# A change to a kernel

A Trainium2 kernel in raw Bass. Each change is traced through the code before it is run; then its result is given, and at the end why.

## The inputs

From the reference program:

~~~python
D_MODEL = 1024
BATCH = 1
SEQ = 256
DEPTH = 2
DEC_BATCH = 1
DEC_SEQ = 32
PAST_LEN = 128
CHUNK = 64
Q_BLOCK = 128
HEAD_DIM = 64
ROPE_THETA = 10000.0
N_HEADS_A = 4
N_KV_A = 2
WINDOW_A = 128
N_HEADS_B = 4
N_IDX_HEADS = 4
IDX_DIM = 64
TOPK_MAX = 256
N_HEADS_C = 4
N_HEADS_D = 4
Q_LORA = 256
KV_LORA = 128
NOPE_DIM = 64
ROPE_DIM = 32
V_DIM_D = 64
D_MIX = (N_HEADS_A + N_HEADS_B + N_HEADS_C) * HEAD_DIM + N_HEADS_D * V_DIM_D
D_FF = 2816
DN_ALPHA = (2 * DEPTH) ** 0.25
DN_BETA = (8 * DEPTH) ** -0.25
LN_EPS = 1e-5
RMS_EPS = 1e-6
IN_SPLITS = (
    N_HEADS_A * HEAD_DIM, N_KV_A * HEAD_DIM, N_KV_A * HEAD_DIM,
    N_HEADS_B * HEAD_DIM, HEAD_DIM, HEAD_DIM,
    N_IDX_HEADS * IDX_DIM, IDX_DIM, N_IDX_HEADS,
    N_HEADS_C * HEAD_DIM, N_HEADS_C * HEAD_DIM, N_HEADS_C * HEAD_DIM,
    Q_LORA, KV_LORA, ROPE_DIM,
)
D_IN = sum(IN_SPLITS)
kernel_name = 'hybrid_streaming_encoder_step'
_drawn_inputs = setup_inputs
def setup_inputs(seed: int = 0) -> dict:
    key = jax.random.key(seed)
    ks = jax.random.split(key, 24)
    def nrm(k, shape, scale):
        return jax.random.normal(k, shape, jnp.float32) * scale
    win = min(WINDOW_A, PAST_LEN)
    return {
        'x_prompt': nrm(ks[0], (BATCH, SEQ, D_MODEL), 1.0),
        'x_sample': nrm(ks[1], (DEC_BATCH, DEC_SEQ, D_MODEL), 1.0),
        'cache_a_k': nrm(ks[2], (DEPTH, DEC_BATCH, win, N_KV_A, HEAD_DIM), 1.0),
        'cache_a_v': nrm(ks[3], (DEPTH, DEC_BATCH, win, N_KV_A, HEAD_DIM), 1.0),
        'cache_b_k': nrm(ks[4], (DEPTH, DEC_BATCH, PAST_LEN, HEAD_DIM), 1.0),
        'cache_b_v': nrm(ks[5], (DEPTH, DEC_BATCH, PAST_LEN, HEAD_DIM), 1.0),
        'cache_b_kidx': nrm(ks[6], (DEPTH, DEC_BATCH, PAST_LEN, IDX_DIM), 1.0),
        'cache_c_k': nrm(ks[7], (DEPTH, DEC_BATCH, PAST_LEN, N_HEADS_C, HEAD_DIM), 1.0),
        'cache_c_v': nrm(ks[8], (DEPTH, DEC_BATCH, PAST_LEN, N_HEADS_C, HEAD_DIM), 1.0),
        'cache_d_ckv': nrm(ks[9], (DEPTH, DEC_BATCH, PAST_LEN, KV_LORA), 1.0),
        'cache_d_krope': nrm(ks[10], (DEPTH, DEC_BATCH, PAST_LEN, ROPE_DIM), 1.0),
        'ln_g': 1.0 + nrm(ks[11], (DEPTH, 3, D_MODEL), 0.02),
        'ln_b': nrm(ks[12], (DEPTH, 3, D_MODEL), 0.02),
        'ffn_gate': nrm(ks[13], (DEPTH, 2, D_MODEL, D_FF), D_MODEL ** -0.5),
        'ffn_up': nrm(ks[14], (DEPTH, 2, D_MODEL, D_FF), D_MODEL ** -0.5),
        'ffn_down': nrm(ks[15], (DEPTH, 2, D_FF, D_MODEL), DN_BETA * D_FF ** -0.5),
        'w_in': nrm(ks[16], (DEPTH, D_MODEL, D_IN), D_MODEL ** -0.5),
        'attn_sinks': nrm(ks[17], (DEPTH, N_HEADS_A), 0.5),
        'g_cq': 1.0 + nrm(ks[18], (DEPTH, Q_LORA), 0.02),
        'g_ckv': 1.0 + nrm(ks[19], (DEPTH, KV_LORA), 0.02),
        'w_uq': nrm(ks[20], (DEPTH, Q_LORA, N_HEADS_D * (NOPE_DIM + ROPE_DIM)), Q_LORA ** -0.5),
        'w_ukv': nrm(ks[21], (DEPTH, KV_LORA, N_HEADS_D * (NOPE_DIM + V_DIM_D)), KV_LORA ** -0.5),
        'w_o': nrm(ks[22], (DEPTH, D_MIX, D_MODEL), DN_BETA * D_MIX ** -0.5),
    }
def setup_inputs(seed=0):
    import zlib
    import numpy as np
    out = dict(_drawn_inputs(seed))
    spreads = {}
    factors = {'cache_c_k': 4.801,
     'cache_d_krope': 3.36,
     'attn_sinks': 54.134,
     'g_cq': 8.0,
     'g_ckv': 2.867}
    for name, (base, spread) in spreads.items():
        noise = np.random.default_rng([zlib.crc32(name.encode()), seed]).standard_normal(out[name].shape)
        drawn = base * np.exp(spread * noise) if base else spread * noise
        out[name] = __import__('jax').numpy.asarray(drawn.astype(out[name].dtype))
    for name, factor in factors.items():
        out[name] = (out[name] * factor).astype(out[name].dtype)
    return out
~~~

## The kernel

This version passes the check below. Parts that the changes do not touch are left out, as marked.

~~~python
from contextlib import ExitStack
import concourse.bass as bass
from concourse import mybir
ALU = mybir.AluOpType
ACT = mybir.ActivationFunctionType
F32 = mybir.dt.float32
F32R = mybir.dt.float32r
BF16 = mybir.dt.bfloat16
AX_X = mybir.AxisListType.X
P = 128
DEPTH = 2
D_MODEL, D_FF = 1024, 2816
SEQ, DEC, PAST = 256, 32, 128
TOK = SEQ + DEC
KEYS = TOK + PAST
SKEYS = PAST + DEC
KD = D_MODEL // P
KF = D_FF // P
HD = 64
Q_LORA, KV_LORA, ROPE_D = 256, 128, 32
# ... lines 21 to 28 left out
GU_CHUNKS = KF
DOWN_SPLIT = (8, 8, 6)
DOWN_CHUNKS = 4 * len(DOWN_SPLIT)
FFN_CHUNKS = GU_CHUNKS + DOWN_CHUNKS
TM_CHUNKS, FM_CHUNKS = 2, 9
MIX_CHUNKS = TM_CHUNKS + FM_CHUNKS + 1
WO_CHUNKS = 4
FFN0_AT, MIX_AT = 0, FFN_CHUNKS
WO_AT = MIX_AT + MIX_CHUNKS
FFN1_AT = WO_AT + WO_CHUNKS
LAYER_CHUNKS = FFN1_AT + FFN_CHUNKS
# ... lines 40 to 49 stand in the diff
def fm_chunk(local):
    return local - MIX_AT - (TM_CHUNKS if local >= TM_AT else 0)
def chunk_width(local):
    for at in (FFN0_AT, FFN1_AT):
        if at + GU_CHUNKS <= local < at + FFN_CHUNKS:
            return DOWN_SPLIT[(local - at - GU_CHUNKS) % 3] * 256
    if TM_AT <= local < TM_AT + TM_CHUNKS:
# ... lines 57 to 72 left out
T_BANK = ((4, 5, 2, 3), (0, 1, 4, 5), (0, 1, 4, 5))
# ... lines 74 to 82 left out
def encoder_program(nc, weights, x_in, ln_gb, rms_g, sinks, k_cache, v_cache, tables, mats, masks, kr_tables,
                    out_y, out_k, out_ka, out_v, out_vs, out_va):
    ctx = ExitStack()
    with ctx:
        at = [16512]
        def sb(name, shape, dt=F32, offset=None):
            size = 2 if dt == BF16 else 4
            n = size
            for d in shape[1:]:
                n *= d
            n = (n + 31) // 32 * 32
            if offset is None:
                offset = at[0]
                at[0] += n
            return nc.alloc_sbuf_tensor_at(name, shape, dt, offset=offset), offset + n
        raw, _ = sb("raw", [P, NRAW, CH])
        w_high, _ = sb("w_high", [P, NSPLIT, CH], F32R)
        w_low, _ = sb("w_low", [P, NSPLIT, CH], F32R)
        hT, _ = sb("hT", [P, KD, TOK])
        x_high, _ = sb("x_high", [P, KD, TOK], F32R)
        x_low, _ = sb("x_low", [P, KD, TOK], F32R)
        z_at = at[0]
        z, _ = sb("z", [P, KD, TOK])
# ... lines 106 to 108 left out
        tab, _ = sb("tab", [P, 2, 2, TOK])
        mat, _ = sb("mat", [P, 6, P])
        kr_tab, _ = sb("kr_tab", [P, 2, 3, 16])
        msk, _ = sb("msk", [P, 1024], BF16)
        gb, _ = sb("gb", [P, DEPTH, 3, 2, KD])
        rg, _ = sb("rg", [P, DEPTH, 3])
        snk, _ = sb("snk", [P, DEPTH, 9])
        eps, _ = sb("eps", [P, 1])
        c_z, _ = sb("c_z", [P, 4, 448], offset=at[0])
        oc_high, e = sb("oc_high", [P, 2, TOK], F32R, offset=at[0])
        oc_low, _ = sb("oc_low", [P, 2, TOK], F32R, offset=e)
        zsq, _ = sb("zsq", [P, 2, TOK])
        zsum, _ = sb("zsum", [P, 2, TOK])
        zsqsum, _ = sb("zsqsum", [P, 2, TOK])
        rstd, _ = sb("rstd", [P, TOK])
        msq, _ = sb("msq", [P, TOK])
        var, _ = sb("var", [P, TOK])
        qs, _ = sb("qs", [P, 2, P])
        phase_at = at[0]
        hid_high, e = sb("hid_high", [P, KF, TOK], F32R, offset=phase_at)
# ... lines 129 to 134 stand in the diff
        kn, e = sb("kn", [P, 2, KEYS], offset=e)
        qn, e = sb("qn", [P, 2, TOK], offset=e)
        qd_rot, e = sb("qd_rot", [P, TOK], offset=e)
        cq_x, e = sb("cq_x", [P, 2, TOK], offset=e)
        relu_l, e = sb("relu_l", [P, 1024], offset=e)
        cq_high, e = sb("cq_high", [P, 2, TOK], F32R, offset=e)
        cq_low, e = sb("cq_low", [P, 2, TOK], F32R, offset=e)
        ckv_high, e = sb("ckv_high", [P, KEYS], F32R, offset=e)
# ... lines 143 to 158 left out
        ps = ctx.enter_context(nc.psum_tensor("ps", [P, 8, 512], F32))
        swap_r, swap_a, ident, ones, minus_later, minus_ones = (mat[:, i, :] for i in range(6))
# ... lines 161 to 165 left out
        m_blk0, m_a1, m_c1 = msk[:, 0:128], msk[:, 128:384], msk[:, 384:640]
        m_strict, id_bf = msk[:, 640:896], msk[:, 896:1024]
        rep_bf, _ = sb("rep_bf", [32, P], BF16, offset=max(ends))
        def sem(name):
            return ctx.enter_context(nc.semaphore(name))
# ... lines 171 to 174 left out
        raw_landed = [sem(f"raw_landed{i}") for i in range(NRAW)]
# ... lines 176 to 178 left out
        low_ready = sem("low_ready")
        chunk_used = sem("chunk_used")
        x_high_ready, x_low_ready = sem("x_high_ready"), sem("x_low_ready")
        h_ready = sem("h_ready")
        silu_ready, gated_ready = sem("silu_ready"), sem("gated_ready")
        hid_high_ready, hid_low_ready = sem("hid_high_ready"), sem("hid_low_ready")
        tile6_ready = sem("tile6_ready")
        z_ready = sem("z_ready")
        zsq_ready = sem("zsq_ready")
# ... lines 188 to 193 stand in the diff
        values_copied = sem("values_copied")
        half_ready, proj_copied = sem("half_ready"), sem("proj_copied")
        swapped = sem("swapped")
# ... lines 197 to 215 left out
        wo_ready = sem("wo_ready")
# ... lines 217 to 222 left out
        def gate_bank(t):
            return (0, 6, 4)[t % 3]
        def down_bank(q):
            return (6, 4)[q % 2]
# ... lines 227 to 234 stand in the diff
            return 16 * (c // NRAW + (c % NRAW > 0))
        def hidden(tensor, t, m):
            if isinstance(m, int):
                return tensor[:, t, :]
            return tensor[:, bass.ds(TURN * m + t, 1), :].rearrange("p o n -> p (o n)")
# ... lines 240 to 246 left out
        def chunk(local):
            n = chunk_width(local)
            return raw[:, local % NRAW, 0:n], w_high[:, local % NSPLIT, 0:n], w_low[:, local % NSPLIT, 0:n]
        block = ctx.enter_context(nc.Block())
        @block.sync
        def _(sp):
            def load(l, local, m):
                c = l * LAYER_CHUNKS + local
                n = chunk_width(local)
                src = weights[l, local, :, 0:n] if isinstance(m, int) else \
                    weights[l, bass.ds(TURN * m + local, 1), :, 0:n].rearrange("o p n -> (o p) n")
                if c >= NRAW:
                    sp.wait_ge(low_ready, TURN * m + (c - NRAW + 1))
                sp.dma_start(raw[:, local % NRAW, 0:n], src).then_inc(raw_landed[c % NRAW], 16)
            for pair in range(4):
                sp.dma_start(first_part(raw[:, 0, :], pair), first_part(weights[0, 0], pair)).then_inc(first_landed[pair], 16)
                sp.dma_start(hT[:, 2 * pair:2 * pair + 2, :], x_in[:, 2 * pair:2 * pair + 2, :]).then_inc(x_landed[pair], 16)
# ... lines 264 to 270 stand in the diff
                        local += TURNS * TURN
                    else:
                        load(l, local, 0)
                        local += 1
            for pair in range(4):
                sp.wait_ge(h_ready, KD * (3 * DEPTH - 1) + 2 * pair + 2)
# ... lines 277 to 279 left out
        def _(pool):
# ... lines 281 to 286 left out
            def link(ins):
                links[0] += 1
                ins.then_inc(pool_link, 1)
                pool.wait_ge(pool_link, links[0])
            def square_sums(n):
                for q in (1, 2):
                    pool.wait_ge(zsq_ready, 5 * n + q + 1)
                    if n % 3 == 1 and q == 2:
                        pool.tensor_tensor(zsqsum[:, :, :], zsqsum[:, :, :], squares(n, q), ALU.add).then_inc(zsqsum_ready, 1)
                        return
                    pool.tensor_tensor(zsqsum[:, :, :], zsqsum[:, :, :], squares(n, q), ALU.add).then_inc(zsq_added, 1)
# ... lines 298 to 300 left out
                pool.tensor_tensor(zsqsum[:, 0, :], zsqsum[:, 0, :], zsq[:, 0, :], ALU.add).then_inc(zsqsum_ready, 1)
            def low(l, local):
                c = l * LAYER_CHUNKS + local
                r, wh, wl = chunk(local)
                pool.wait_ge(low_ready, c)
                pool.wait_ge(high_ready, c + 1)
                for i in range(4):
                    n = slice(512 * i, 512 * i + 512)
                    ins = pool.tensor_tensor(wl[:, n], r[:, n], wh[:, n].bitcast(F32), ALU.subtract)
                ins.then_inc(low_ready, 1)
            for l in range(DEPTH):
                square_sums(3 * l)
                pool.wait_ge(chunk_used, l * LAYER_CHUNKS + FFN_CHUNKS)
# ... lines 314 to 339 left out
        def _(pe):
            links = [0]
            def link(mm):
                links[0] += 1
                mm.then_inc(pe_link, 1)
                pe.wait_ge(pe_link, links[0])
            def three(out, wh, wl, xh, xl, first, last):
                pe.matmul(out, wh, xh, start=first, stop=False, skip_group_check=True)
                pe.matmul(out, wh, xl, start=False, stop=False, skip_group_check=True)
                return pe.matmul(out, wl, xh, start=False, stop=last, skip_group_check=True)
            def ffn(l, i):
                f, base = 2 * l + i, (FFN0_AT, FFN1_AT)[i]
                event = 3 * l + (0, 2)[i]
                def gate_up(t, k, m=0):
                    _, wh, wl = (a.rearrange("p (g k n) -> p g k n", g=2, k=KD) for a in chunk(base + t))
                    if l == i == t == 0:
                        if k < 6:
                            pe.wait_ge(first_low, k // 2 + 1)
                        else:
# ... lines 359 to 365 stand in the diff
                                   x_high[:, k, :], x_low[:, k, :], k == 0, k == KD - 1)
                    if k == KD - 1:
                        mm.then_inc(chunk_used, 1)
# ... lines 369 to 380 stand in the diff
                            pe.matmul(out, wl[:, g, k, :], x_high[:, k, :], start=False, stop=False, skip_group_check=True)
                            both.append((out, wh[:, g, k, :], g))
                    pe.wait_ge(x_low_ready, KD * event + k + 1)
                    for out, wh, g in both:
                        mm = pe.matmul(out, wh, x_low[:, k, :], start=False, stop=(k == KD - 1), skip_group_check=True)
                        if k == KD - 1 and g == 1:
                            mm.then_inc(chunk_used, 1)
                if event == 0:
# ... lines 389 to 406 stand in the diff
                        pe.wait_ge(z_ready, 5 * event + q - 1)
                    tile = 0
                    for third, n in enumerate(DOWN_SPLIT):
                        local = base + GU_CHUNKS + 3 * q + third
                        _, wh, wl = (a.rearrange("p (f n) -> p f n", f=n) for a in chunk(local))
                        pe.wait_ge(low_ready, l * LAYER_CHUNKS + local + 1)
# ... lines 413 to 415 left out
                        for j, d in order:
                            if q == 0 and d == 0:
                                pe.wait_ge(hid_low_ready, f * KF + tile + j + 1)
                            mm = three(ps[:, down_bank(q) + d, 0:TOK], wh[:, j, d * P:(d + 1) * P],
                                       wl[:, j, d * P:(d + 1) * P], hid_high[:, tile + j, :], hid_low[:, tile + j, :],
                                       tile + j == 0, tile + j == KF - 1)
                            if q == 3 and third == 2 and d == 0 and j == n - 1:
                                mm.then_inc(tile6_ready, 1)
                        tile += n
                        mm.then_inc(chunk_used, 1)
                stats_most(event)
# ... lines 427 to 447 stand in the diff
                mean, square = stat_banks(n)
                pe.wait_ge(z_ready, 5 * (n + 1))
# ... lines 450 to 458 stand in the diff
                    mm = pe.matmul(ps[:, bank + j, 0:TOK], swap_a, rope_x[:, r % 2, j, :], start=True, stop=True)
                mm.then_inc(swapped, 1)
            def head(h):
# ... lines 462 to 562 left out
            def bcast(m, n):
                return m.rearrange("p (o k) -> p o k", o=1).to_broadcast([P, n, m.shape[-1]])
            def transposes(l, s):
                pe.wait_ge(probs_ready, 3 * l + s + 1)
                pr = prob[:, s % 2, :]
                for g in range(4):
                    bank = T_BANK[s][g]
# ... lines 570 to 637 left out
            ONE, OTHER, BOTH = range(0, 2), range(2, 4), range(0, 4)
            def out_projection(l, local, side, bank, rows, tiles=(0, 1)):
                _, wh, wl = (a.rearrange("p (k n) -> p k n", k=4) for a in chunk(local))
                pe.wait_ge(low_ready, l * LAYER_CHUNKS + local + 1)
                names = WO_PARTS[(local - WO_AT) // 2]
                pe.wait_ge(o_low_ready, 4 * l + RUN.index(names[rows[-1] // 2]) + 1)
                for k in rows:
                    xh, xl = (o[:, k % 2, :] for o in o_halves(names[k // 2]))
                    for d in tiles:
                        c = (2 * side + d) * P
                        mm = three(ps[:, bank + d, 0:TOK], wh[:, k, c:c + P], wl[:, k, c:c + P], xh, xl, k == 0, k == 3)
                return mm
# ... lines 650 to 680 left out
            def mixer(l):
                event = 3 * l + 1
                def weights_of(i):
                    return (a.rearrange("p (j k n) -> p j k n", j=len(FM_TILES[i]), k=KD) for a in chunk(fm_local(i))[1:])
                def first_four(k):
                    pe.wait_ge(x_high_ready, KD * event + k + 1)
                    both = []
                    for i in range(2):
                        wh, wl = weights_of(i)
# ... lines 690 to 701 left out
                def token_major(k):
                    _, wh, wl = (a.rearrange("p (k n) -> p k n", k=4) for a in chunk(TM_AT + k // 4))
# ... lines 704 to 713 left out
                def project(i):
                    wh, wl = weights_of(i)
# ... lines 716 to 765 left out
                local = WO_AT - 1
                _, wh, wl = chunk(local)
# ... lines 768 to 784 left out
                pe.wait_ge(low_ready, l * LAYER_CHUNKS + local + 1)
# ... lines 786 to 803 left out
                d_values(5).then_inc(chunk_used, 1)
# ... lines 805 to 811 left out
                out_projection(l, WO_AT, 0, 0, BOTH).then_inc(part_ready, 1)
                pe.wait_ge(exp_ready, 3 * l + 2)
                out_projection(l, WO_AT, 1, 2, BOTH).then_inc(chunk_used, 1)
                transposes(l, 1)
                pe.wait_ge(exp_ready, 3 * l + 3)
                out_projection(l, WO_AT + 1, 0, 6, BOTH).then_inc(part_ready, 1)
# ... lines 818 to 820 left out
                pe.wait_ge(part_added, 4 * l + 3)
                out_projection(l, WO_AT + 1, 1, 6, BOTH).then_inc(chunk_used, 1)
                weighted(l, 3)
# ... lines 824 to 834 stand in the diff
                mixer(l)
                stats_rest(3 * l + 1)
                ffn(l, 1)
                stats_rest(3 * l + 2)
        @block.scalar
        def _(act):
            links = [0]
            def link(ins):
                links[0] += 1
                ins.then_inc(act_link, 1)
                act.wait_ge(act_link, links[0])
            split = [1]
            def high_until(n):
                while split[0] < min(n, DEPTH * LAYER_CHUNKS):
                    high_part(split[0])
                    split[0] += 1
            def high_part(c, m=0):
                r, wh, _ = chunk(c % LAYER_CHUNKS)
                act.wait_ge(raw_landed[c % NRAW], 16 * TURN // NRAW * m + landed(c))
                if c >= NSPLIT:
                    act.wait_ge(chunk_used, TURN * m + (c - NSPLIT + 1))
                act.activation(wh, r, ACT.Copy).then_inc(high_ready, 1)
            def ffn(l, i):
                f, base = 2 * l + i, l * LAYER_CHUNKS + (FFN0_AT, FFN1_AT)[i]
                def high(t, m=0):
                    act.wait_ge(gated_ready, TURN * m + (f * KF + t + 1))
                    act.activation(hidden(hid_high, t, m), gated[:, t % 2, :], ACT.Copy).then_inc(hid_high_ready, 1)
                def silu(t, m=0):
                    if isinstance(m, int):
                        high_until(base + t + NSPLIT)
                    else:
                        high_part(base + t + NSPLIT - 1, m)
                    act.wait_ge(chunk_used, TURN * m + (base + t + 1))
                    if f * KF + t > 1:
                        act.wait_ge(gated_ready, TURN * m + (f * KF + t - 1))
                    act.activation(silu_g[:, t % 2, :], ps[:, gate_bank(t), 0:TOK], ACT.Silu).then_inc(silu_ready, 1)
                    if t > 0:
                        high(t - 1, m)
                if f == 0:
                    act.preload_act_table_set("silu_and_others")
# ... lines 875 to 912 stand in the diff
                if n < 3 * DEPTH - 1:
                    for j in range(1, KD):
                        act.wait_ge(norm_ready, KD * n + j + 1)
                        act.activation(x_high[:, j, :], z[:, j, :], ACT.Identity,
# ... lines 917 to 923 stand in the diff
                                   bias=gb[:, l, which, 1, j:j + 1]).then_inc(h_ready, 1)
            def softmax(l, s, scale):
                b1, b0 = SCORES_AT[s], SCORES_AT[s] + 2
                pr, neg, total = prob[:, s % 2, :], neg_m[:, s % 2, :], sums[:, s % 2, :]
                act.wait_ge(max_ready, 2 * (3 * l + s) + 1)
                for h in range(4):
                    ins = act.activation(pr[:, 512 + 256 * h:768 + 256 * h], ps[:, b1 + h // 2, 256 * (h % 2):256 * (h % 2) + 256],
                                         ACT.Exp, bias=neg[:, h:h + 1], scale=scale, accum_out=total[:, h:h + 1])
# ... lines 932 to 941 left out
            def copy_t(l, s):
                for g in ((0, 1, 2) if s == 0 else (0, 2)):
# ... lines 944 to 946 left out
                    act.activation(probT[:, 512 * g:512 * g + 512], ps[:, T_BANK[s][g], :], ACT.Copy).then_inc(t_copied_act, 1)
            def out_high(l, run):
                act.wait_ge(weighted_ready, 4 * l + run + 1)
                act.activation(o_halves(RUN[run])[0], ps[:, PV_BANK[run]:PV_BANK[run] + 2, 0:TOK],
                               ACT.Copy).then_inc(o_high_ready, 1)
            def mixer(l):
                base = l * LAYER_CHUNKS + MIX_AT
                def finished(t):
                    i = [t in tile for tile in FM_TILES].index(True)
                    if t == FM_TILES[i][-1]:
                        act.wait_ge(chunk_used, l * LAYER_CHUNKS + fm_local(i) + 1)
                    else:
                        act.wait_ge(half_ready, PAIRS * l + i + 1)
                def copy(dst, t, scale=1.0):
                    finished(t)
                    act.activation(dst, ps[:, tile_bank(t), 0:TOK], ACT.Copy, scale=scale).then_inc(proj_copied, 1)
# ... lines 963 to 969 left out
                def latent_rstd(r):
                    act.wait_ge(latent_summed, 2 * l + r + 1)
                    out = (msq, var)[r]
                    link(act.activation(out[:, :], ps[:, r, 0:TOK], ACT.Ln, bias=eps[:, :],
                                        scale=1.0 / (Q_LORA, KV_LORA)[r]))
                    act.activation(out[:, :], out[:, :], ACT.Exp, scale=-0.5).then_inc(latent_rstd_ready, 1)
# ... lines 976 to 1077 left out
        def _(dve):
            links = [0]
            def link(ins):
                links[0] += 1
                ins.then_inc(dve_link, 1)
                dve.wait_ge(dve_link, links[0])
            split = [1]
            def low_until(n):
                while split[0] < min(n, DEPTH * LAYER_CHUNKS):
                    c = split[0]
                    if by_pool(c):
                        split[0] += 1
                        continue
                    if by_pool(c - 1):
                        dve.wait_ge(low_ready, c)
                    low_part(c)
                    split[0] += 1
            def low_part(c, m=0):
                r, wh, wl = chunk(c % LAYER_CHUNKS)
                dve.wait_ge(high_ready, TURN * m + (c + 1))
                dve.tensor_tensor(wl, r, wh.bitcast(F32), ALU.subtract).then_inc(low_ready, 1)
            def low_half(c, half):
# ... lines 1100 to 1102 left out
                r, wh, wl = (a.rearrange("p (h n) -> p h n", h=2)[:, half, :] for a in chunk(c % LAYER_CHUNKS))
                if half == 0:
                    dve.wait_ge(high_ready, c + 1)
                if half == 1 and by_pool(c - 1):
                    dve.wait_ge(low_ready, c)
                ins = dve.tensor_tensor(wl, r, wh.bitcast(F32), ALU.subtract)
                if half == 1:
                    ins.then_inc(low_ready, 1)
                    split[0] += 1
            def ffn(l, i):
                f, base = 2 * l + i, l * LAYER_CHUNKS + (FFN0_AT, FFN1_AT)[i]
                def low(t, m=0):
                    dve.wait_ge(hid_high_ready, TURN * m + (f * KF + t + 1))
                    dve.tensor_tensor(hidden(hid_low, t, m), gated[:, t % 2, :], hidden(hid_high, t, m).bitcast(F32),
                                      ALU.subtract).then_inc(hid_low_ready, 1)
                def gate(t, m=0):
                    if isinstance(m, int):
                        low_until(base + t + NSPLIT)
                    else:
                        low_part(base + t + NSPLIT - 1, m)
                    dve.wait_ge(silu_ready, TURN * m + (f * KF + t + 1))
                    if f * KF + t > 1:
                        dve.wait_ge(hid_low_ready, TURN * m + (f * KF + t - 1))
                    dve.scalar_tensor_tensor(out=gated[:, t % 2, :], in0=silu_g[:, t % 2, :], scalar=0.5,
                                             in1=ps[:, gate_bank(t) + 1, 0:TOK], op0=ALU.mult, op1=ALU.mult)\
# ... lines 1128 to 1142 stand in the diff
                        low_until(base + GU_CHUNKS + 3 * q + third + NSPLIT - (q == 3 and third == 2))
                    if q == 3:
                        low_half(base + FFN_CHUNKS + 1, 0)
# ... lines 1146 to 1152 stand in the diff
                    at_, count = tiles
                    if at_ == 6:
                        dve.wait_ge(tile6_ready, n + 1)
                    elif used is not None:
                        dve.wait_ge(chunk_used, used)
                    zt, out = z[:, at_:at_ + count, :], ps[:, bank + at_ % 2:bank + at_ % 2 + count, 0:TOK]
                    if n % 3 == 1:
                        dve.tensor_tensor(zt, zt, out, ALU.add).then_inc(z_ready, 1)
                    else:
                        dve.scalar_tensor_tensor(out=zt, in0=hT[:, at_:at_ + count, :], scalar=DN_ALPHA,
                                                 in1=out, op0=ALU.mult, op1=ALU.add).then_inc(z_ready, 1)
                    if at_ == 6:
                        if n % 3 != 1:
                            low_half(after, 1)
                            dve.wait_ge(z_ready, 5 * n + 4)
# ... lines 1168 to 1173 stand in the diff
                if n % 3 == 1 and q == 2:
                    ins.then_inc(zsum_ready, 1)
                else:
                    link(ins)
                if n % 3 != 1 and q == 2:
# ... lines 1179 to 1184 stand in the diff
                l, which = n // 3, n % 3
                def center(j):
                    dve.scalar_tensor_tensor(out=z[:, j, :], in0=stat_banks(n)[0], scalar=-1.0 / D_MODEL, in1=z[:, j, :],
                                             op0=ALU.mult, op1=ALU.add).then_inc(centered, 1)
                def scale(j):
                    dve.wait_ge(centered, KD * n + j + 1)
                    dve.scalar_tensor_tensor(out=z[:, j, :], in0=z[:, j, :], scalar=gb[:, l, which, 0, j:j + 1],
                                             in1=rstd[:, :], op0=ALU.mult, op1=ALU.mult).then_inc(norm_ready, 1)
                def high_first():
                    if n == 3 * DEPTH - 1:
                        return
                    dve.wait_ge(norm_ready, KD * n + 1)
                    dve.tensor_scalar(x_high[:, 0, :], z[:, 0, :], gb[:, l, which, 1, 0:1], None, ALU.add)                       .then_inc(x_high_ready, 1)
                def low(j):
                    if n == 3 * DEPTH - 1:
                        return
                    dve.wait_ge(x_high_ready, KD * (n + 1) + j + 1)
                    dve.scalar_tensor_tensor(out=x_low[:, j, :], in0=z[:, j, :], scalar=gb[:, l, which, 1, j:j + 1],
                                             in1=x_high[:, j, :].bitcast(F32), op0=ALU.add,
                                             op1=ALU.subtract).then_inc(x_low_ready, 1)
                dve.wait_ge(msq_ready, n + 1)
                dve.wait_ge(stat_ready, n + 1)
                link(dve.scalar_tensor_tensor(out=var[:, :], in0=stat_banks(n)[1], scalar=1.0 / D_MODEL, in1=msq[:, :],
                                              op0=ALU.mult, op1=ALU.subtract))
# ... lines 1209 to 1214 stand in the diff
                scale(1)
                for j in range(2, KD):
                    center(j)
                    low(j - 2)
                    scale(j)
                low(KD - 2)
                low(KD - 1)
            def key_rotation(l):
# ... lines 1223 to 1230 left out
                for h in range(2):
                    ins = dve.tensor_tensor(kr_b[:, :, h, :], x[:, :, 1 - h, :], sin, ALU.mult)
                link(ins)
                dve.tensor_tensor(kr_t[:, :, 0, :], kr_a[:, :, 0, :], kr_b[:, :, 0, :], ALU.subtract)
                dve.tensor_tensor(kr_t[:, :, 1, :], kr_a[:, :, 1, :], kr_b[:, :, 1, :], ALU.add).then_inc(kr_roped, 1)
# ... lines 1236 to 1239 left out
            def rope_rest(l, r):
# ... lines 1241 to 1244 left out
                if tile is None:
                    dve.tensor_tensor(kT[0:64, KI, 0:TOK], rope_a[0:64, 0, :], rope_b[0:64, 0, :], ALU.add)
                    dve.tensor_tensor(kT[64:128, KB, 0:TOK], rope_a[64:128, 0, :], rope_b[64:128, 0, :], ALU.add)
                    ins = dve.tensor_tensor(kT[:, KA, 0:TOK], rope_a[:, 1, :], rope_b[:, 1, :], ALU.add)
                else:
# ... lines 1250 to 1254 left out
                    ins = dve.tensor_tensor(qT[:, tile:tile + 2, :], rope_a[:, :, :], rope_b[:, :, :], ALU.add)
                ins.then_inc(roped, 1)
                dve.wait_ge(roped, ROPED * l + r + 1)
            def rope_d(l):
# ... lines 1259 to 1262 left out
                dve.tensor_tensor(qd_rot[:, :], rope_a[:, 0, :], rope_b[:, 0, :], ALU.add).then_inc(roped, 1)
# ... lines 1264 to 1332 left out
            def copy_t(l, s):
                for g in ((3,) if s == 0 else (1, 3)):
                    bank = T_BANK[s][g]
# ... lines 1336 to 1348 left out
            def mixer(l):
# ... lines 1350 to 1389 left out
                for j in range(2):
                    ins = dve.scalar_tensor_tensor(out=cq_x[:, j, :], in0=cq_x[:, j, :], scalar=rg[:, l, j:j + 1],
# ... lines 1392 to 1436 left out
            def part(l, q):
# ... lines 1438 to 1442 left out
                bank = (0, 2, 6, 6)[q]
# ... lines 1444 to 1486 left out
        for i, base in enumerate((FFN0_AT, FFN1_AT)):
# ... lines 1488 to 1520 left out
    for which, half in ((0, 16), (1, 32)):
# ... lines 1522 to 1549 left out
def kernel(**inputs):
# ... lines 1551 to 1554 left out
    ins = {k: np.asarray(v) for k, v in inputs.items()}
# ... lines 1556 to 1558 left out
    gb = np.stack([ins["ln_g"], ins["ln_b"]], 2).reshape(DEPTH, 3, 2, KD, P).transpose(4, 0, 1, 2, 3)
# ... lines 1560 to 1594 left out
~~~

## The check

Each version is built for the chip and then run in the instruction-level simulator with its race detector on. The run must end, and the outputs must be finite and agree with the reference within bounds. A version can fail by a data race, a semaphore race, a deadlock, NaN or inf, wrong values, a read of memory that it has not written, or a refusal by the build. The simulator fills memory that was never written with NaN and refuses most reads of bytes that still belong to an earlier tile.

## Change 1, to the kernel above

~~~diff
--- before.py
+++ after.py
@@ -40,10 +40,12 @@
 TM_AT = MIX_AT + 2
 POOL_LOW = tuple(range(WO_AT, FFN1_AT + 1))
 NRAW, NSPLIT = 3, 3
-TURN, ALONE = 6, 2
+TURN, ALONE = 6, 4
 KEEP_CLOCK = 8
-TURNS = (GU_CHUNKS - 2 * ALONE) // TURN
-assert TURNS * TURN + 2 * ALONE == GU_CHUNKS and TURN % NRAW == 0 and TURN % NSPLIT == 0
+TURNS = (GU_CHUNKS - ALONE) // TURN
+assert TURNS * TURN + ALONE == GU_CHUNKS and TURN % NRAW == 0 and TURN % NSPLIT == 0
+EARLY = (1, 2, 4)
+ZW = SEQ + DEC + 2
 assert LAYER_CHUNKS % NRAW == 0 and LAYER_CHUNKS % NSPLIT == 0
 def fm_local(i):
     return MIX_AT + i + (TM_CHUNKS if i >= 2 else 0)
@@ -129,6 +131,10 @@
         hid_low, e = sb("hid_low", [P, KF, TOK], F32R, offset=e)
         silu_g, e = sb("silu_g", [P, 2, TOK], offset=e)
         gated, e = sb("gated", [P, 2, TOK], offset=e)
+        zx_high, e = sb("zx_high", [P, KD, ZW], F32R, offset=e)
+        zx_low, e = sb("zx_low", [P, KD, ZW], F32R, offset=e)
+        minus_mean, e = sb("minus_mean", [P, TOK], offset=e)
+        shift, e = sb("shift", [P, 2, 2], offset=e)
         ends = [e]
         qT, e = sb("qT", [P, 8, TOK], offset=phase_at)
         kT, e = sb("kT", [P, 7, KEYS], offset=e)
@@ -188,6 +194,9 @@
         zsq_added = sem("zsq_added")
         zsum_ready, zsqsum_ready = sem("zsum_ready"), sem("zsqsum_ready")
         mean_ready, stat_ready = sem("mean_ready"), sem("stat_ready")
+        zx_high_ready, zx_low_ready = sem("zx_high_ready"), sem("zx_low_ready")
+        mean_copied = sem("mean_copied")
+        early_read, early_scaled = sem("early_read"), sem("early_scaled")
         msq_ready, var_ready = sem("msq_ready"), sem("var_ready")
         rstd_ready = sem("rstd_ready")
         centered, norm_ready = sem("centered"), sem("norm_ready")
@@ -227,8 +236,11 @@
         def squares_added(n, q):
             return 2 * n + q - (n + 1) // 3
         def stat_banks(n):
-            bank = 4 if n % 3 == 1 else 2
-            return ps[:, bank, 0:TOK], ps[:, bank + 1, 0:TOK]
+            return ps[:, 2, 0:TOK], ps[:, 3, 0:TOK]
+        def next_chunks(n):
+            return (n // 3 + (n % 3 == 2)) * LAYER_CHUNKS + (MIX_AT, FFN1_AT, FFN0_AT)[n % 3]
+        def early_before(n):
+            return EARLY.index(n)
         def by_pool(c):
             return c % LAYER_CHUNKS in POOL_LOW and c > 1
         def landed(c):
@@ -264,7 +276,7 @@
             for l in range(DEPTH):
                 local = int(l == 0)
                 while local < LAYER_CHUNKS:
-                    if local in (FFN0_AT + 2 * ALONE, FFN1_AT + 2 * ALONE):
+                    if local in (FFN0_AT + ALONE, FFN1_AT + ALONE):
                         with sp.Fori(0, TURNS) as m:
                             for u in range(TURN):
                                 load(l, local + u, m)
@@ -359,7 +371,7 @@
                             pe.wait_ge(low_ready, 1)
                     elif k == 0:
                         pe.wait_ge(low_ready, TURN * m + (l * LAYER_CHUNKS + base + t + 1))
-                    if k == 0 and f * KF + t > 2:
+                    if k == 0 and t > 3:
                         pe.wait_ge(gated_ready, TURN * m + (f * KF + t - 2))
                     for g in range(2):
                         mm = three(ps[:, gate_bank(t) + g, 0:TOK], wh[:, g, k, :], wl[:, g, k, :],
@@ -369,12 +381,10 @@
                 def first_two(k):
                     pe.wait_ge(x_high_ready, KD * event + k + 1)
                     both = []
-                    for t in range(2):
+                    for t in (1, 2):
                         _, wh, wl = (a.rearrange("p (g k n) -> p g k n", g=2, k=KD) for a in chunk(base + t))
                         if k == 0:
                             pe.wait_ge(low_ready, l * LAYER_CHUNKS + base + t + 1)
-                            if f * KF + t > 2:
-                                pe.wait_ge(gated_ready, f * KF + t - 2)
                         for g in range(2):
                             out = ps[:, gate_bank(t) + g, 0:TOK]
                             pe.matmul(out, wh[:, g, k, :], x_high[:, k, :], start=(k == 0), stop=False, skip_group_check=True)
@@ -389,18 +399,20 @@
                     for k in range(KD):
                         pe.wait_ge(x_low_ready, k + 1)
                         gate_up(0, k)
-                    for k in range(KD):
-                        gate_up(1, k)
+                    for t in (1, 2):
+                        for k in range(KD):
+                            gate_up(t, k)
+                    pe.wait_ge(gated_ready, 1)
                 else:
                     for k in range(KD):
                         first_two(k)
+                    pe.wait_ge(early_read, early_before(event - 1) + 1)
+                for k in range(KD):
+                    gate_up(3, k)
                 with pe.Fori(0, TURNS) as m:
                     for t in range(ALONE, ALONE + TURN):
                         for k in range(KD):
                             gate_up(t, k, m)
-                for t in range(GU_CHUNKS - ALONE, GU_CHUNKS):
-                    for k in range(KD):
-                        gate_up(t, k)
                 pe.wait_ge(gated_ready, f * KF + GU_CHUNKS - 1)
                 for q in range(4):
                     if q > 1:
@@ -427,21 +439,24 @@
             def stats_most(n):
                 if n == 0:
                     pe.wait_ge(const_landed, 8 * 16)
-                pe.wait_ge(zsum_ready, n + 1)
                 if n % 3 != 1:
+                    if n in EARLY:
+                        early_tile(n, 0)
+                    pe.wait_ge(zsum_ready, n + 1)
                     pe.matmul(ps[:, 2, 0:TOK], ones, zsum[:, 0, :], start=True, stop=False, skip_group_check=True)
                 else:
+                    pe.wait_ge(zsum_ready, n + 1)
                     for i in range(2):
-                        pe.matmul(ps[:, 4, 0:TOK], ones, zsum[:, i, :], start=(i == 0), stop=False, skip_group_check=True)
+                        pe.matmul(ps[:, 2, 0:TOK], ones, zsum[:, i, :], start=(i == 0), stop=False, skip_group_check=True)
             def stats_rest(n):
                 if n % 3 == 1:
                     pe.wait_ge(zsqsum_ready, n + 1)
                     for i in range(2):
-                        pe.matmul(ps[:, 5, 0:TOK], ones, zsqsum[:, i, :], start=(i == 0), stop=False, skip_group_check=True)
+                        pe.matmul(ps[:, 3, 0:TOK], ones, zsqsum[:, i, :], start=(i == 0), stop=False, skip_group_check=True)
                     pe.wait_ge(z_ready, 5 * n + 4)
-                    pe.matmul(ps[:, 4, 0:TOK], ones, z[:, 6, :], start=False, stop=False, skip_group_check=True)
+                    pe.matmul(ps[:, 2, 0:TOK], ones, z[:, 6, :], start=False, stop=False, skip_group_check=True)
                     pe.wait_ge(zsq_ready, 5 * n + 4)
-                    pe.matmul(ps[:, 5, 0:TOK], ones, zsq[:, 0, :], start=False, stop=False, skip_group_check=True)
+                    pe.matmul(ps[:, 3, 0:TOK], ones, zsq[:, 0, :], start=False, stop=False, skip_group_check=True)
                 else:
                     pe.wait_ge(zsqsum_ready, n + 1)
                     pe.matmul(ps[:, 3, 0:TOK], ones, zsqsum[:, 0, :], start=True, stop=False, skip_group_check=True)
@@ -450,9 +465,23 @@
                 pe.matmul(mean, ones, z[:, 7, :], start=False, stop=True, skip_group_check=True).then_inc(mean_ready, 1)
                 pe.wait_ge(zsq_ready, 5 * (n + 1))
                 pe.matmul(square, ones, zsq[:, 1, :], start=False, stop=True, skip_group_check=True).then_inc(stat_ready, 1)
-                if n < 3 * DEPTH - 1:
+                if n in EARLY:
+                    for k in range(0 if n % 3 == 1 else 1, KD):
+                        early_tile(n, k)
+                elif n < 3 * DEPTH - 1:
                     for _ in range(KEEP_CLOCK):
-                        pe.matmul(ps[:, 3 if n % 3 == 1 else 5, :], id_bf, bcast(m_blk0, 4), start=True, stop=True)
+                        pe.matmul(ps[:, 5, :], id_bf, bcast(m_blk0, 4), start=True, stop=True)
+            def early_tile(n, k):
+                c = next_chunks(n)
+                _, wh, wl = (a.rearrange("p (g k n) -> p g k n", g=2, k=KD) for a in chunk(c % LAYER_CHUNKS))
+                if k == 0:
+                    pe.wait_ge(low_ready, c + 1)
+                pe.wait_ge(zx_low_ready, KD * early_before(n) + k + 1)
+                for g in range(2):
+                    mm = three(ps[:, gate_bank(0) + g, 0:ZW], wh[:, g, k, :], wl[:, g, k, :], zx_high[:, k, :], zx_low[:, k, :],
+                               k == 0, k == KD - 1)
+                if k == KD - 1:
+                    mm.then_inc(chunk_used, 1)
             def swap(l, r, bank):
                 pe.wait_ge(proj_copied, TILES * l + ROPES[r][0] + 2)
                 for j in range(2):
@@ -824,11 +853,11 @@
                 out_projection(l, WO_AT + 2, 0, 4, ONE)
                 out_projection(l, WO_AT + 2, 0, 4, OTHER).then_inc(wo_ready, 1)
                 pe.wait_ge(part_added, 4 * l + 4)
-                out_projection(l, WO_AT + 2, 1, 6, BOTH).then_inc(chunk_used, 1)
-                out_projection(l, WO_AT + 3, 0, 2, BOTH).then_inc(wo_ready, 1)
-                out_projection(l, WO_AT + 3, 1, 0, BOTH, (0,)).then_inc(tile6_ready, 1)
+                out_projection(l, WO_AT + 2, 1, 2, BOTH).then_inc(chunk_used, 1)
+                out_projection(l, WO_AT + 3, 0, 0, BOTH).then_inc(wo_ready, 1)
+                out_projection(l, WO_AT + 3, 1, 6, BOTH, (0,)).then_inc(tile6_ready, 1)
                 stats_most(event)
-                out_projection(l, WO_AT + 3, 1, 0, BOTH, (1,)).then_inc(chunk_used, 1)
+                out_projection(l, WO_AT + 3, 1, 6, BOTH, (1,)).then_inc(chunk_used, 1)
             for l in range(DEPTH):
                 ffn(l, 0)
                 stats_rest(3 * l)
@@ -875,38 +904,55 @@
                 if i == 1:
                     act.wait_ge(stored, 6 * 16 * (l + 1))
                 for t in range(ALONE):
-                    silu(t)
+                    if f > 0 and t == 0:
+                        act.wait_ge(early_scaled, early_before(3 * l + i - 1 + (i == 1)) + 1)
+                        act.activation(silu_g[:, 0, :], silu_g[:, 0, :], ACT.Silu, bias=shift[:, 0, 1:2]).then_inc(silu_ready, 1)
+                    else:
+                        silu(t)
                 assert split[0] == base + ALONE + NSPLIT - 1
                 with act.Fori(0, TURNS) as m:
                     for t in range(ALONE, ALONE + TURN):
                         silu(t, m)
                 split[0] += TURNS * TURN
-                for t in range(GU_CHUNKS - ALONE, GU_CHUNKS):
-                    silu(t)
                 high(GU_CHUNKS - 1)
                 act.preload_act_table_set("natural_log_exp_and_others")
                 for q in range(4):
                     for third in range(3):
                         high_until(base + GU_CHUNKS + 3 * q + third + NSPLIT)
                     square(3 * l + (0, 2)[i], q)
+            def early_high(n, j):
+                if n in EARLY:
+                    act.activation(zx_high[:, j, 0:TOK], z[:, j, :], ACT.Copy,
+                                   scale=gb[:, n // 3, n % 3, 0, j:j + 1]).then_inc(zx_high_ready, 1)
             def square(n, q):
                 act.wait_ge(z_ready, 5 * n + q + 1)
                 if q == 0:
                     act.activation(zsqsum[:, :, :], z[:, 0:2, :], ACT.Square).then_inc(zsq_ready, 1)
+                    if n in EARLY:
+                        act.activation(zx_high[:, :, TOK:ZW].rearrange("p k c -> p c k"), gb[:, n // 3, n % 3, :, :], ACT.Copy)
+                    early_high(n, 0)
+                    early_high(n, 1)
                 else:
                     if q == 2 and n % 3 != 1:
                         act.wait_ge(zsq_added, squares_added(n, 1))
                     if q == 3:
                         act.wait_ge(zsq_added, squares_added(n, 1 if n % 3 == 1 else 2))
                         act.activation(zsq[:, 0, :], z[:, 6, :], ACT.Square).then_inc(zsq_ready, 1)
+                        early_high(n, 6)
                         act.wait_ge(z_ready, 5 * (n + 1))
                         act.activation(zsq[:, 1, :], z[:, 7, :], ACT.Square).then_inc(zsq_ready, 1)
+                        early_high(n, 7)
                         return
                     act.activation(squares(n, q), z[:, 2 * q:2 * q + 2, :], ACT.Square).then_inc(zsq_ready, 1)
+                    early_high(n, 2 * q)
+                    early_high(n, 2 * q + 1)
             def norm(n):
                 l, which = n // 3, n % 3
                 act.wait_ge(mean_ready, n + 1)
                 act.activation(msq[:, :], stat_banks(n)[0], ACT.Square, scale=1.0 / D_MODEL).then_inc(msq_ready, 1)
+                if n in EARLY:
+                    act.activation(minus_mean[:, :], stat_banks(n)[0], ACT.Copy, scale=-1.0 / D_MODEL).then_inc(mean_copied, 1)
+                    high_until(next_chunks(n) + NSPLIT)
                 act.wait_ge(var_ready, n + 1)
                 link(act.activation(rstd[:, :], var[:, :], ACT.Ln))
                 act.activation(rstd[:, :], rstd[:, :], ACT.Exp, scale=-0.5).then_inc(rstd_ready, 1)
@@ -917,7 +963,7 @@
                                        bias=gb[:, l, which, 1, j:j + 1]).then_inc(x_high_ready, 1)
                         if which > 0 and j == 4:
                             act.preload_act_table_set("silu_and_others")
-                    high_until((l + (which == 2)) * LAYER_CHUNKS + (MIX_AT, FFN1_AT, FFN0_AT)[which] + NSPLIT)
+                    high_until(next_chunks(n) + NSPLIT + (n in EARLY))
                 for j in range(KD):
                     act.wait_ge(norm_ready, KD * n + j + 1)
                     act.activation(hT[:, j, :], z[:, j, :], ACT.Identity,
@@ -1128,15 +1174,34 @@
                        .then_inc(gated_ready, 1)
                     if t > 0:
                         low(t - 1, m)
+                def early_gate():
+                    n = 3 * l + i - 1 + (i == 1)
+                    dve.wait_ge(chunk_used, base + 1)
+                    dve.wait_ge(mean_copied, early_before(n) + 1)
+                    link(dve.tensor_copy(shift[:, :, :], ps[:, gate_bank(0):gate_bank(0) + 2, TOK:ZW]))
+                    for g, out in ((0, silu_g[:, 0, :]), (1, gated[:, 0, :])):
+                        ins = dve.scalar_tensor_tensor(out=out, in0=minus_mean[:, :], scalar=shift[:, g, 0:1],
+                                                       in1=ps[:, gate_bank(0) + g, 0:TOK], op0=ALU.mult, op1=ALU.add)
+                    ins.then_inc(early_read, 1)
+                    dve.wait_ge(early_read, early_before(n) + 1)
+                    low_until(base + 1 + NSPLIT)
+                    dve.tensor_tensor(silu_g[:, 0, :], silu_g[:, 0, :], rstd[:, :], ALU.mult).then_inc(early_scaled, 1)
+                    dve.tensor_scalar(shift[:, 1, 1:2], shift[:, 1, 1:2], 0.5, None, ALU.mult)
+                    link(dve.scalar_tensor_tensor(out=gated[:, 0, :], in0=gated[:, 0, :], scalar=0.5, in1=rstd[:, :],
+                                                  op0=ALU.mult, op1=ALU.mult))
+                    dve.wait_ge(silu_ready, f * KF + 1)
+                    dve.scalar_tensor_tensor(out=gated[:, 0, :], in0=gated[:, 0, :], scalar=shift[:, 1, 1:2],
+                                             in1=silu_g[:, 0, :], op0=ALU.add, op1=ALU.mult).then_inc(gated_ready, 1)
                 for t in range(ALONE):
-                    gate(t)
+                    if f > 0 and t == 0:
+                        early_gate()
+                    else:
+                        gate(t)
                 assert split[0] == base + ALONE + NSPLIT - 1
                 with dve.Fori(0, TURNS) as m:
                     for t in range(ALONE, ALONE + TURN):
                         gate(t, m)
                 split[0] += TURNS * TURN
-                for t in range(GU_CHUNKS - ALONE, GU_CHUNKS):
-                    gate(t)
                 low(GU_CHUNKS - 1)
                 for q in range(4):
                     for third in range(3):
@@ -1146,7 +1211,7 @@
                     residual(3 * l + (0, 2)[i], q, base + GU_CHUNKS + 3 * q + 3, base + FFN_CHUNKS + 1)
             def residual(n, q, used, after):
                 ge(dve, h_ready, KD * n)
-                bank = (4, 6, 2, 0)[q] if n % 3 == 1 else down_bank(q)
+                bank = (4, 2, 0, 6)[q] if n % 3 == 1 else down_bank(q)
                 if n % 3 == 1:
                     dve.wait_ge(part_added, 4 * (n // 3) + q + 1)
                 for tiles in ((2 * q, 2),) if q < 3 else ((6, 1), (7, 1)):
@@ -1168,6 +1233,7 @@
                             dve.tensor_tensor(zsum[:, 0, :], zsum[:, 0, :], z[:, 6, :], ALU.add).then_inc(zsum_ready, 1)
                 zq = z[:, 2 * q:2 * q + 2, :]
                 if q in (0, 3):
+                    early_low(n, q)
                     return
                 dve.wait_ge(z_ready, 5 * n + q + 1)
                 ins = dve.tensor_tensor(zsum[:, :, :], z[:, 0:2, :] if q == 1 else zsum[:, :, :], zq, ALU.add)
@@ -1179,6 +1245,20 @@
                     link(dve.tensor_tensor(zsum[:, 0, :], zsum[:, 0, :], zsum[:, 1, :], ALU.add))
                 if n % 3 == 1:
                     low_half(after, q - 1)
+                early_low(n, q)
+            def early_low(n, q):
+                if n not in EARLY:
+                    return
+                l, which = n // 3, n % 3
+                if q == 0:
+                    dve.wait_ge(zx_high_ready, KD * early_before(n) + 1)
+                    dve.tensor_tensor(zx_low[:, :, TOK:ZW].rearrange("p k c -> p c k"), gb[:, l, which, :, :],
+                                      zx_high[:, :, TOK:ZW].rearrange("p k c -> p c k").bitcast(F32), ALU.subtract)
+                for j in (2 * q, 2 * q + 1):
+                    dve.wait_ge(zx_high_ready, KD * early_before(n) + j + 1)
+                    dve.scalar_tensor_tensor(out=zx_low[:, j, 0:TOK], in0=z[:, j, :], scalar=gb[:, l, which, 0, j:j + 1],
+                                             in1=zx_high[:, j, 0:TOK].bitcast(F32), op0=ALU.mult,
+                                             op1=ALU.subtract).then_inc(zx_low_ready, 1)
             def norm(n):
                 if n == 0:
                     dve.wait_ge(const_landed, 8 * 16)
@@ -1209,6 +1289,8 @@
                 dve.tensor_scalar(var[:, :], var[:, :], 0.0, LN_EPS, ALU.max, ALU.add).then_inc(var_ready, 1)
                 center(0)
                 center(1)
+                if n in EARLY:
+                    low_until(next_chunks(n) + NSPLIT)
                 dve.wait_ge(rstd_ready, n + 1)
                 scale(0)
                 high_first()
~~~

### Trace

1. Hunks in order.
- Constants: `ALONE` 2→4 and now at the front only, `TURNS`=(22-4)/6=3, `EARLY=(1,2,4)`, `ZW`=290.
- SBUF: `zx_high`, `zx_low`, `minus_mean`, `shift` placed after `gated`.
- Five new semaphores.
- `stat_banks` becomes banks 2 and 3 for every n. Helpers `next_chunks` and `early_before` are added.
- SP: the loop starts at local 4, as before.
- PE: `gate_up` waits from t>3, `first_two` covers t 1 and 2, `gate_up(3)` follows `early_read`, and the tail loop goes. The stat matmuls move, `early_tile` writes banks 0 and 1, and WO outputs go to banks 2, 0, 6.
- ACT: `early_high`, the `minus_mean` copy, extra `high_until`, and Silu with a bias.
- DVE: `early_gate`, `early_low`, `low_until` in `norm`, and residual banks (4,2,0,6).

2. Space, in bytes per partition. Base 16512; the three weight buffers 3·24576=73728; `hT`, `x_high`, `x_low`, `z` 4·9216=36864; `tab` through `eps` 10656; `zsq` through `qs` 11392. The phase therefore starts at 149152 if the unprinted lines 106-108 add nothing. Then 55296 for hid, silu and gated, 18560 for the zx pair, 1152, and 32 give 224192. With `rep_bf` (256) that is 224448, against 224 KiB = 229376. It fits by 4928, subject to lines 106-108 and 143-158.

3. Algebra. `early_tile` gives W(g·z) in columns 0:288, W·g in column 288, and W·b in 289. DVE forms W(gz) − mean·Wg, multiplies by `rstd`, and ACT adds Wb inside Silu. The up half is 0.5·up·rstd + 0.5·Wb, times silu. This equals the normalised result, including the old factor 0.5. Column shapes agree: `"p k c -> p c k"` is [P,2,8], as is `gb[:, l, which, :, :]`. A 290-wide output stays in one bank.

4. Split counters. For f>0, ACT's `norm` ends with `high_until(next+4)`, so split is base+4; `silu(1)`, `silu(2)`, `silu(3)` leave base+4, base+5, base+6. The assert wants base+4+3-1 = base+6, which agrees. DVE goes to base+4 in `early_gate`, then base+6 at `gate(3)`. For f=0 both reach 6. Loop trips treat base+6..11, base+12..17, base+18..23. Chunks base+22 and base+23 are down chunks of width 8·256=2048, the same as gate/up, so the static slice holds. Split becomes base+24, and the first down wait asks base+25.

5. Could PE, ACT and DVE block each other around the early tile? At n=2, chunk c has its low part made by the down loop's `low_until` calls (exclusive base+FFN_CHUNKS+1), so `low_ready >= c+1` is met. `early_low(n,0)` needs `zx_high_ready`, issued by ACT after `z_ready`, which DVE has already raised. In `norm`, chunk next+2 needs `chunk_used` next, met by the last down or WO chunk. Chunk next+3 needs next+1, supplied by `early_tile` at k=7. `first_two` needs `low_ready` base+3, supplied by DVE's `norm`. No cycle is visible. ACT's order inside the mixer tail is not printed.

6. PSUM reuse. Banks 0 and 1 at n=1: residual q=2 reads them, and `early_tile` runs after `z_ready >= 5*(n+1)`. At n=2, tile 21 sat there; `hid_low_ready` for all 22 tiles precedes the down matmuls' end. `gate_up(3)` overwrites banks 0 and 1 after `early_read`: event 2 waits 1, event 3 waits 2, event 5 waits 3. At t=4, bank 6 waits `gated_ready` f·22+2, which covers t=1. Bank 2 at n=1: `zsum_ready` comes after residual q=1 read it. These are ordered.

7. `early_gate` dependences. `shift` is linked before its use as a scalar. `early_read` closes the two partial results. `early_scaled` precedes the Silu. The 0.5 scaling of `shift` precedes a linked instruction. The last STT waits `silu_ready` f·22+1, and `silu(2)` waits `gated_ready` f·22+1 before rewriting slot 0. Sound.

8. Is the new ACT read of bank 2 ordered against DVE? ACT issues `activation(msq..., stat_banks(n)[0], ...).then_inc(msq_ready, 1)` and then `activation(minus_mean[:, :], stat_banks(n)[0], ...).then_inc(mean_copied, 1)`. DVE leaves on `msq_ready` and `stat_ready`, reads bank 3 for `var`, clamps, then runs `center(0)`, whose in0 is `stat_banks(n)[0]`, bank 2. The wait on `mean_copied` stands only in `early_gate`, after all centering, and DVE's `norm` takes no wait on it before `center(0)`. The Trainium skill's PSUM page says two engines reading one bank and quadrant at once collide too. The old code had only the msq read, closed by `msq_ready`. Typical timing separates the new pair (a linked DVE op and a clamp lie between), but no semaphore does. This stays open for n=1, 2 and 4.

9. Lifetime of the phase region. Before the change, ACT first took `act.wait_ge(stored, 6 * 16 * (l + 1))` at i=1, and only then wrote `silu_g`. Now DVE's `early_gate` writes `silu_g[:, 0, :]` and `gated[:, 0, :]` without that wait. ACT writes `zx_high` from residual q=0 of n=1 while PE still reads the `o_halves` for WO_AT+2 and WO_AT+3. The new buffers lie at phase offsets 55296 to 75040. The printed attention buffers reach 40320 by the end of `ckv_high`, and the unprinted ones (values, probabilities) follow. `c_z` and `oc_high` are overlaid elsewhere, so space was scarce and attention data beyond 55296 is plausible. Whether a store source or o half lies there cannot be read from the printed lines.

10. Operands. Copy with a per-partition scale from `gb` fits ACTIVATE's pointer-scale form. DVE takes one PSUM input in each new op, and the F32R writes keep the high/low pattern.

11. Weighing. Arithmetic, counters, chunk order and bank recycling hold. The faults in sight are both of one kind: the bank 2 read by ACT that nothing orders against `center(0)`, and phase-region writes moved ahead of the `stored` wait and of PE's last o reads. The first is certain as a missing order, though it is only read against read and may not coincide. The second depends on unprinted offsets. The forecast leans to a race, with substantial room for a pass.

Verdict before the run: it fails with a data race (chance of passing: 45 in 100).

### Result

The version failed with a data race.

~~~text
PsumBankConflict: PSUM bank conflict (core 0): DVE READ(ps) and the earlier Activation READ(ps) both use PSUM bank 2, partitions 0-31, and nothing orders them: the earlier instruction is Activation instruction #227 and engine DVE is only synchronized with Activation instructions through #226.
Prior Instruction I-7844 : ACT Activation out=[dt.float32@minus_mean_83_set:[[288, 128], [1, 288]]] in=[dt.float32@ps_set+1024:[[4096, 128], [1, 288]], 0, -0.0009765625, 0] func=ActivationFunctionType.Copy  update:S[mean_copied]++1
Current Instruction I-9508 : DVE TensorScalarPtr out=[dt.float32@z_55_set:[[2304, 128], [1, 288]]] in=[dt.float32@ps_set+1024:[[4096, 128], [1, 288]], -0.0009765625, dt.float32@z_55_set:[[2304, 128], [1, 288]]] op0=AluOpType.mult reverse0=False op1=AluOpType.add reverse1=False apply_transpose=False is_tensor_scalar_addr=False is_scalar_tensor_tensor=True is_tensor_tensor_scan=False negate_second_output=False  update:S[centered]++1
~~~

## Trying a fix

Step 8 found this. Activation #227 is the `minus_mean` copy that raises `mean_copied`; DVE's I-9508 is a `center` read of bank 2, ordered only through #226, the `msq` square. For n in `EARLY`, DVE must wait on `mean_copied` before `center(0)`, which also covers `center(1)` and later ones.

~~~diff
--- before.py
+++ after.py
@@ -1288,4 +1288,6 @@
                                               op0=ALU.mult, op1=ALU.subtract))
                 dve.tensor_scalar(var[:, :], var[:, :], 0.0, LN_EPS, ALU.max, ALU.add).then_inc(var_ready, 1)
+                if n in EARLY:
+                    dve.wait_ge(mean_copied, early_before(n) + 1)
                 center(0)
                 center(1)
~~~

ACT raises `mean_copied` right after the msq square, before its `high_until` and before `var_ready`, so the new wait closes no cycle. Counts 1, 2 and 3 match n = 1, 2 and 4. Every later `center` inherits the order. The remaining risk is a second fault hidden by the first: `early_gate` writes the phase region without the `stored` wait, and unprinted buffers or stores may lie there. Chance of passing: 77 in 100.

The patched version passed the check.

The pass confirms that the missing order was the whole fault the check saw; the patched version was not run on a chip. The wait cures it: DVE's bank 2 reads in `norm` now follow ACT's copy. It gives up only the freedom of `center(0)`, `center(1)` and the DVE work behind them to run before that copy ends, and leaves the same wait in `early_gate` redundant. The forecast's doubt about the phase region rests on left-out lines.

## Why change 1 failed

The deciding rule is that two engines may not access one PSUM bank and quadrant at once, read against read included. The Trainium skill's PSUM page states it. Before the change, `msq_ready` was enough, since the `msq` square was ACT's only read of the mean's bank (`stat_banks(n)[0]`) in `norm`.

The PSUM page measured a ScalarE read with a VectorE read as an error with wrong data when they overlap. On a chip the copy follows the `msq` read directly, while DVE has a linked operation and a clamp first, so overlap seems unlikely; not run.

The trace in hindsight. The trace's forecast was right, and step 8 decided it.

Step 10 is false in "DVE takes one PSUM input in each new op": only the `shift` copy and the two operations on `minus_mean` read PSUM. The `early_low`, `rstd` and 0.5 operations read none.

Step 9 rested on left-out buffer offsets. The patched version keeps those writes, still without a `stored` wait in `early_gate`, and the check found no fault there. Whether the buffers fit (step 2) and the deadlock doubt of step 5 are likewise settled for the check by the same pass; the exact 4928 bytes spare still depends on left-out lines.

To carry over. When a second PSUM read is added behind one whose semaphore releases another engine, check that the other engine's next access to the same bank and quadrant is ordered against the added read too, even if both only read.
